# A change to a kernel

A Trainium2 kernel in Tile for eight cores. Each change is traced through the code before it is run; then its result is given, and at the end why.

## The inputs

From the reference program:

~~~python
D_MODEL = 1024
BATCH = 1
SEQ = 512
DEPTH = 2
GRID_W = 64
CTX_LEN = 256
HEAD_DIM = 64
NA_HEADS = 6
NA_WIN_R = 8
NA_WIN_C = 16
SG_GROUPS = 4
SG_CHUNK = 128
GQA_Q_HEADS = 6
GQA_KV_HEADS = 2
Q_BLOCK = 128
ROPE_THETA = 10000.0
D_A = NA_HEADS * HEAD_DIM
D_B = SG_GROUPS * HEAD_DIM
D_C = GQA_Q_HEADS * HEAD_DIM
D_MIX = D_A + D_B + D_C
D_KV_C = GQA_KV_HEADS * HEAD_DIM
IN_SIZES = (D_A, D_A, D_A, 2 * D_B, D_C, D_KV_C, D_KV_C)
D_IN = 3 * D_A + 2 * D_B + D_C + 2 * D_KV_C
D_FF = int(math.ceil(8 * D_MODEL / 3 / 256)) * 256
N_MOD = 6
ALPHA = (2 * DEPTH) ** 0.25
BETA = (8 * DEPTH) ** -0.25
LN_EPS = 1e-6
kernel_name = "hybrid_na_sgmlp_gqa_deepnorm_prefix"
_drawn_inputs = setup_float32
def setup_float32(seed: int = 0) -> dict:
    key = jax.random.key(0)
    ks = jax.random.split(key, 24)
    n = jax.random.normal
    f = jnp.float32
    return {
        "x": n(ks[0], (BATCH, SEQ, D_MODEL), f),
        "c": n(ks[1], (BATCH, D_MODEL), f),
        "ctx": n(ks[2], (BATCH, CTX_LEN, D_MODEL), f),
        "c_ctx": n(ks[3], (D_MODEL,), f),
        "w_mod": n(ks[4], (DEPTH, D_MODEL, N_MOD * D_MODEL), f) * (0.5 * D_MODEL ** -0.5),
        "b_mod": n(ks[5], (DEPTH, N_MOD * D_MODEL), f) * 0.02,
        "w_in": n(ks[6], (DEPTH, D_MODEL, D_IN), f) * D_MODEL ** -0.5,
        "rpb": n(ks[7], (DEPTH, NA_HEADS, 2 * NA_WIN_R - 1, 2 * NA_WIN_C - 1), f) * 0.02,
        "w_s": n(ks[8], (DEPTH, SG_GROUPS, SG_CHUNK, SG_CHUNK), f) * SG_CHUNK ** -0.5,
        "b_s": n(ks[9], (DEPTH, SG_GROUPS, SG_CHUNK), f) * 0.02,
        "g_sgu": 1.0 + 0.02 * n(ks[10], (DEPTH, D_B), f),
        "g_q": 1.0 + 0.02 * n(ks[11], (DEPTH, HEAD_DIM), f),
        "g_k": 1.0 + 0.02 * n(ks[12], (DEPTH, HEAD_DIM), f),
        "g_out": 1.0 + 0.02 * n(ks[13], (DEPTH, D_MIX), f),
        "w_o": n(ks[14], (DEPTH, D_MIX, D_MODEL), f) * (D_MIX ** -0.5 * BETA),
        "ln1_g": 1.0 + 0.02 * n(ks[15], (DEPTH, D_MODEL), f),
        "ln1_b": 0.02 * n(ks[16], (DEPTH, D_MODEL), f),
        "w_ffn_in": n(ks[17], (DEPTH, D_MODEL, 2 * D_FF), f) * D_MODEL ** -0.5,
        "w_ffn_out": n(ks[18], (DEPTH, D_FF, D_MODEL), f) * (D_FF ** -0.5 * BETA),
        "ln2_g": 1.0 + 0.02 * n(ks[19], (DEPTH, D_MODEL), f),
        "ln2_b": 0.02 * n(ks[20], (DEPTH, D_MODEL), f),
    }
def setup_float32(seed=0):
    import zlib
    import numpy as np
    out = dict(_drawn_inputs(seed))
    spreads = {}
    factors = {'b_mod': 3.26, 'rpb': 8.0, 'b_s': 8.0, 'g_sgu': 8.0, 'g_q': 8.0, 'g_k': 8.0, 'g_out': 8.0}
    for name, (base, spread) in spreads.items():
        noise = np.random.default_rng([zlib.crc32(name.encode()), seed]).standard_normal(out[name].shape)
        drawn = base * np.exp(spread * noise) if base else spread * noise
        out[name] = jnp.asarray(drawn.astype(out[name].dtype))
    for name, factor in factors.items():
        out[name] = (out[name] * factor).astype(out[name].dtype)
    return out
def setup_inputs():
    return {k: jnp.asarray(v).astype(jnp.bfloat16) for k, v in setup_float32(0).items()}
~~~

## The kernel

This version passes the check below. Parts that the changes do not touch are left out, as marked.

~~~python
import contextlib
import numpy as np
import concourse.bass as bass
from concourse import mybir
BF = mybir.dt.bfloat16
H = mybir.dt.float16
F32 = mybir.dt.float32
ALU = mybir.AluOpType
ACT = mybir.ActivationFunctionType
AX = mybir.AxisListType
G8 = [list(range(8))]
EPS = 1e-6
# ... lines 13 to 25 left out
def const_tables():
# ... lines 27 to 41 left out
    C = np.zeros((8, 96, 2, 2, 16), np.float32)
    S = np.zeros((8, 96, 2, 2, 16), np.float32)
    C[:, 64:] = 1.0
    C[:, :64, :, 0] = C[:, :64, :, 1] = cos.reshape(8, 64, 2, 16)
    S[:, :64, :, 0] = -sin.reshape(8, 64, 2, 16)
    S[:, :64, :, 1] = sin.reshape(8, 64, 2, 16)
    CS = np.stack([C.reshape(8, 96, 64), S.reshape(8, 96, 64)], 2)
    return J, mask, np.ascontiguousarray(CS)
def kernel(tc, ins, outs):
# ... lines 51 to 62 left out
    with (
        tc.sbuf_pool(name="cst", bufs=1) as cst,
        tc.sbuf_pool(name="wts", bufs=1) as wts,
        tc.sbuf_pool(name="act", bufs=1) as act,
        tc.sbuf_pool(name="wk", bufs=1) as wk,
        tc.psum_pool(name="psS", bufs=2) as psS,
        tc.psum_pool(name="psB", bufs=4) as psB,
        contextlib.ExitStack() as stack,
        contextlib.ExitStack() as stack2,
    ):
        def bank2(name):
            return psS.tile([128, 2, 512], F32, tag="S", name=name)
        def bank1(name, dt=F32):
            return psB.tile([128, 512 if dt == F32 else 1024], dt, tag="B", name=name)
        stack.enter_context(tc.manual_schedule(engines={mybir.EngineType.PE, mybir.EngineType.SP}))
        def gather(parts, stream=None):
            trig = []
            with tc.collective(replica_groups=G8, shared_outs=[p[0] for p in parts], sems=len(parts),
                               stream=stream) as cc:
                incs = []
                for (dst, src, pat), sem in zip(parts, cc.sems):
                    if pat is None:
                        incs.append(cc.remote_dma_broadcast_einops(dst, src, remote_sem=sem,
                                                                   rearrange="R P S F -> S P R F"))
                    else:
                        incs.append(cc.remote_dma_broadcast_einops(dst, src, remote_sem=sem, repeat=pat))
                    trig.append(cc.last_trigger)
                for (dst, src, pat), sem, inc in zip(parts, cc.sems, incs):
                    cc.wait_inc(sem, inc, acquire=[dst])
            return trig
        def after(dma, trig):
            tc.add_manual_dep(dma.ins, trig.ins.name, SYNC, reason="weights stream behind the exchange")
# ... lines 95 to 98 left out
        xtok = act.tile([96, 1024], BF, name="xtok", tag="big", bufs=5)
# ... lines 100 to 104 left out
        def load_wm(l, j):
            t = wts.tile([128, 8, 256], BF, name=f"wm{l}{j}", tag="wm", bufs=2)
# ... lines 107 to 112 left out
        def load_brow(l):
            ds = []
            for j in range(3):
                lj = l * 3 + j
                dst = brow[0][:] if lj == 0 else brow[1][2 * lj - 2:2 * lj, :]
                if lj:
                    ds.append(D.dma_start(out=dst, in_=ins["b_mod"][l, bass.ds(pid * 256 + j * 2048, 256)].rearrange(
# ... lines 120 to 160 left out
        def warm(bank, n):
            for _ in range(2 * n):
                mm(bank[:, 0:256], lhsT=ident[:], rhs=wz[:], start=True, stop=True)
        th = wk.tile([16, 2, 128], F32, tag="fa", bufs=2, name="th")
# ... lines 165 to 173 left out
        pt = bank1("pt", H)
# ... lines 175 to 178 left out
        def bias_cols(i):
            n = (2, 10)[i]
            pb = bank1(f"pb{i}", BF)
# ... lines 182 to 200 left out
        def mod_blocks(name, blocks, defer=False):
            nb = len(blocks)
            ps = bank1(f"pm{name}")
# ... lines 204 to 210 left out
            for bi, (l, j) in enumerate(blocks):
                c0 = l * 6 + j * 2
                ready = V.tensor_tensor(snd[:, bi * 2:bi * 2 + 2, :], pv[:, bi * 2:bi * 2 + 2, :],
                                bcol[:, c0:c0 + 2].unsqueeze(2).to_broadcast([128, 2, 2]), op=ALU.add)
            rcv = cst.tile([128, 8, nb * 4], F32, name=f"mr{name}")
            tr = gather([(rcv[:], snd[:].rearrange("p a v -> p (a v)"), "R p f -> S p R f")])
# ... lines 217 to 231 left out
        def load_small(l):
            ds = []
            ds.append(D.dma_start(out=wsr[0:64, l], in_=ins["w_s"][l, :, bass.ds(p2, 64), :].rearrange("g p q -> p g q")))
            ds.append(D.dma_start(out=wsr[64:96, l],
                                  in_=ins["w_s"][l, :, bass.ds(p4, 32), :].rearrange("g p q -> p g q")))
            with nc.allow_non_contiguous_dma(reason="small bias load"):
                ds.append(D.dma_start(out=bsr[0:64, l], in_=ins["b_s"][l, :, bass.ds(p2, 64)].rearrange("g p -> p g")))
                ds.append(D.dma_start(out=bsr[64:96, l], in_=ins["b_s"][l, :, bass.ds(p4, 32)].rearrange("g p -> p g")))
# ... lines 240 to 243 left out
        def ln_gen(u, n, name, box, bank=None, tg="", fine=False):
            sq = wk.tile([128, 8, n], BF, tag=f"sq{n}{tg}", name=f"sq{name}")
            V.tensor_tensor(sq[:], u, u, op=ALU.mult)
            yield
            st = bank(f"st{name}")[:, 0] if bank else bank1(f"st{name}")
# ... lines 249 to 251 left out
            for k in range(8):
                mm(sv[:, 1, :], lhsT=ones[:], rhs=sq[:, k], start=(k == 0), stop=(k == 7))
# ... lines 254 to 265 left out
            if fine:
                yield
            V.tensor_tensor(d[:], d[:], rs[:].unsqueeze(1).to_broadcast([128, 8, n]), op=ALU.mult)
            box.append(d[:])
        def postsum_gen(xin, ypsum, gE, n, name, box, bank=None, tg="", fine=False):
# ... lines 271 to 275 left out
            yield from ln_gen(u[:], n, name, box, bank, tg, fine)
# ... lines 277 to 285 left out
        def expand_mod(l, sc, sh, v):
            expand((f"m{sc}", l, v), mraw(l, sc, v))
            expand((f"m{sh}", l, v), mraw(l, sh, v))
# ... lines 289 to 291 left out
        def twonorm_gen(xdst, xin, ypsum, gE, n, ig, l, scE, shE, hdsts, name, bank=None, tg="", fine=False):
            box = []
            yield from postsum_gen(xin, ypsum, gE, n, name, box, bank, tg, fine)
            affine(xdst, box[0], (f"ln{ig // 2}g", l, 0), (f"ln{ig // 2}b", l, 0))
            if hdsts is not None:
                yield from ln_gen(xdst, n, f"h{name}", box, bank, tg, fine)
                affine(hdsts, box[1], scE, shE)
        def step(g):
            return next(g, StopIteration) is not StopIteration
        def fast(g):
            with tc.high_priority():
                return step(g)
        def lazy(g):
            while step(g):
                pass
        def drain(*gs):
            for g in gs:
                while fast(g):
                    pass
        biasb, wsx, wsc = [], [], []
        def bias_setup(l):
            pr_ = bank1(f"prr{l}", BF)
            tp(pr_[0:62, 0:24], rr[:, l, :], ident[0:24, 0:24])
            rT = cst.tile([62, 24], BF, name=f"rT{l}")
            V.tensor_copy(rT[:], pr_[0:62, 0:24])
            yield
            bb = cst.tile([128, 3, 8, 64], BF, name=f"bias{l}", tag="bias")
            biasb.append(bb)
            pbks = []
            for q in range(2):
                pbk = bank2(f"pbk{l}{q}")
                for ci in range(32):
                    cp = q * 32 + ci
                    mm(pbk[:, ci // 16, (ci % 16) * 24:(ci % 16) * 24 + 24],
                       lhsT=Jt[:, 63 - cp:127 - cp, :].rearrange("p x h -> p (x h)"), rhs=rT[:], start=True, stop=True)
                pbks.append(pbk)
                yield
            for q, pbk in enumerate(pbks):
                for b in range(2):
                    c0 = q * 32 + b * 16
                    V.tensor_tensor(
                        bb[:].rearrange("p a i c -> p (a i) c")[:, :, c0:c0 + 16],
                        pbk[:, b, 0:384].rearrange("p (c a) -> p a c", a=24),
                        maskt[:, c0:c0 + 16].unsqueeze(1).to_broadcast([128, 24, 16]), op=ALU.add)
                    yield
        h = act.tile([128, 8, 96], H, tag="h", bufs=2, name="h0")
        A.activation(bag[:, 2:3], bag[:, 1:2], ACT.Ln, bias=epsc[0:96])
        A.activation(bag[:, 3:4], bag[:, 2:3], ACT.Exp, scale=-0.5)
        xh0 = act.tile([96, 1024], H, tag="big", bufs=5, name="xh0")
        V.tensor_scalar(xh0[:], xtok[:], bag[:, 0:1], bag[:, 3:4], op0=ALU.subtract, op1=ALU.mult)
        pxh = bank1("pxh", H)
        warm(bank1("pwm"), 1)
        for k in range(8):
            tp(pxh[:, k * 96:(k + 1) * 96], xh0[:, k * 128:(k + 1) * 128], identh[0:96, 0:96])
        px = bank1("px", BF)
        for k in range(8):
            tp(px[:, k * 96:(k + 1) * 96], xtok[:, k * 128:(k + 1) * 128], ident[0:96, 0:96])
        xT = act.tile([128, 8, 96], H, tag="xT", bufs=2, name="xT0")
        xhT = wk.tile([128, 8, 96], H, tag="rB", bufs=2, name="xhT0")
        V.tensor_copy(xhT[:].rearrange("p k t -> p (k t)"), pxh[:, 0:768])
        cols_a()
        m0 = modg[0, 0]
        ks = 6
        for k in range(ks, 8):
            for v, (a, b) in enumerate(((0, 64), (64, 96))):
                A.activation(h[:, k, a:b], xhT[:, k, a:b], ACT.Identity, bias=m0[:, 0, v, k:k + 1], scale=m0[:, 1, v, k:k + 1])
        for half, op in ((1, ALU.mult), (0, ALU.add)):
            for v, (a, b) in enumerate(((0, 64), (64, 96))):
                V.tensor_tensor(h[:, 0:ks, a:b], (xhT if half else h)[:, 0:ks, a:b],
                                m0[:, half, v, 0:ks].unsqueeze(2).to_broadcast([128, ks, b - a]), op=op)
        A.copy(xT[:].rearrange("p k t -> p (k t)"), px[:, 0:768])
        ropeC, ropeS = [], []
        def rope_tables(l, e):
            rc = cst.tile([96, 8, 64], F32, name=f"rc{l}")
            rsn = cst.tile([96, 8, 64], F32, name=f"rsn{l}")
            ropeC.append(rc)
            ropeS.append(rsn)
            for i, (a, b) in ((1, (6, 8)), (0, (0, 6))):
                g8 = cst.tile([96, 2, 64], F32, name=f"g8{l}{i}", tag="g8", bufs=2)
                e.tensor_scalar(g8[:, 0, :], gqk[:, i, l, :], 1.0 if i else 0.125, None, op0=ALU.mult)
                gv4 = g8[:].rearrange("p w (a s f) -> p w a s f", a=2, s=2)
                for s in range(2):
                    e.tensor_copy(gv4[:, 1, :, s, :], gv4[:, 0, :, 1 - s, :])
                for t, w in ((rc, 0), (rsn, 1)):
                    e.tensor_tensor(t[:, a:b, :], CSt[:, w, :].unsqueeze(1).to_broadcast([96, b - a, 64]),
                                    g8[:, w, :].unsqueeze(1).to_broadcast([96, b - a, 64]), op=ALU.mult)
                yield
        tabs0 = rope_tables(0, V)
        step(tabs0)
        bdx = act.tile([128, 6, 128], H, name="bdx")
        bdc = act.tile([128, 3, 2, 64], H, name="bdc")
        P.memset(bdx[:], 0.0)
        P.memset(bdc[:], 0.0)
# ... lines 385 to 391 stand in the diff
                    next(g)
                except StopIteration as e:
                    return e.value
        def project_kv(*a):
            return drain_ret(kv_gen(*a))
        def kv_gen(l, p0, p1, name, gate=None, nw=0):
            w = win[l]
            n = p1 - p0
            pr_ = slice(p0, p1)
            if l not in gk:
                gk[l] = act.tile([128, 8, 4, 96], H, name=f"gk{l}", tag="gk")
                gvt[l] = act.tile([96, 8, 776], H, name=f"gv{l}", tag="gv")
            hh = h[:, :, p0:p1]
            tpos = dict(tile_position=(0, 64)) if p0 else {}
            pkv = bank1(f"pkv{name}")
            warm(pkv, nw)
            for k in range(8):
                mm(pkv[pr_, 0:256], lhsT=hh[:, k, :], rhs=w[:, k, 2048:2304], start=(k == 0), stop=(k == 7), **tpos)
            if p0 == 0:
# ... lines 411 to 422 stand in the diff
                                op=ALU.add)
# ... lines 424 to 431 stand in the diff
                    q5 = qk[pr_, 0:nh * 64].rearrange("p (h a s f) -> p (h a) s f", a=2, s=2, f=16)
                    t5 = t2[pr_, 0:nh * 64].rearrange("p (h a s f) -> p (h a) s f", a=2, s=2, f=16)
                    r5 = ropeS[l][pr_, h0:h1, :].rearrange("p h (a s f) -> p (h a) s f", a=2, s=2)
                    V.tensor_tensor(t5[:, :, s, :], q5[:, :, 1 - s, :], r5[:, :, s, :], op=ALU.mult)
                yield
                V.tensor_tensor(t1[pr_, 0:nh * 64], t1[pr_, 0:nh * 64], t2[pr_, 0:nh * 64], op=ALU.add)
                for a, b, dst in dsts:
                    V.tensor_tensor(dst, t1[pr_, a * 64:b * 64].rearrange("p (h c) -> p h c", c=64),
                                    ss[pr_, a:b].unsqueeze(2).to_broadcast([n, b - a, 64]), op=ALU.mult)
            rg = rope_gen(pkv[pr_, 0:128], 6, 8, [(0, 2, qr[pr_, 6:8, :])])
            step(rg)
            kT = wk.tile([128, 4, 96], H, tag=f"kT{p0}", name=f"kT{name}")
            pkz = bank1(f"pk{name}")
            for pr in range(3):
# ... lines 446 to 453 stand in the diff
            pvv = bank1(f"pvv{name}")
            for k in range(8):
# ... lines 456 to 461 stand in the diff
            if n == 96:
# ... lines 463 to 469 stand in the diff
        def project_q(l, p0, p1, name, qr, rope):
            project_qa(l, p0, p1, name)
            drain(project_qc(l, p0, p1, name, qr, rope))
        def project_qa(l, p0, p1, name):
            w = win[l]
            n = p1 - p0
            pr_ = slice(p0, p1)
            hh = h[:, :, p0:p1]
            if True:
                pqa = bank1(f"pqa{name}")
                for pr in range(3):
                    for k in range(8):
                        mm(pqa[:, pr * n:(pr + 1) * n], lhsT=w[:, k, pr * 128:(pr + 1) * 128],
                           rhs=hh[:, k, :], start=(k == 0), stop=(k == 7))
                qa3 = pqa[:, 0:3 * n].rearrange("p (a t) -> p a t", a=3)
                for hf in range(2):
                    r = slice(hf * 64, hf * 64 + 64)
                    A.activation(bdx[r, 0:3, hf:128:2], qa3[r, :, 0:64], ACT.Copy, scale=0.125)
                    if n == 96:
                        A.activation(bdc[r, :, 0, hf * 32:hf * 32 + 32], qa3[r, :, 64:96], ACT.Copy, scale=0.125)
        def project_qc(l, p0, p1, name, qr, rope):
            w = win[l]
            pr_ = slice(p0, p1)
            hh = h[:, :, p0:p1]
            if True:
                pqc = bank1(f"pqc{name}")
                for k in range(8):
                    mm(pqc[pr_, 0:384], lhsT=hh[:, k, :], rhs=w[:, k, 1664:2048], start=(k == 0), stop=(k == 7))
                yield from rope(pqc[pr_, 0:384], 0, 6, [(b * 3, b * 3 + 3, qr[pr_, 0:6, :].rearrange("p (a b) c -> p b a c", b=2)[:, b])
                                             for b in range(2)])
        def flip_q(l, p0, p1, name, qr):
            n = p1 - p0
            pr_ = slice(p0, p1)
            if True:
                pqt = bank1(f"pqt{name}", H)
                for i in range(3):
                    tp(pqt[:, i * n:(i + 1) * n], qr[pr_, 2 * i:2 * i + 2, :].rearrange("p a c -> p (a c)"),
                       identh[pr_, pr_])
                q3 = pqt[:, 0:3 * n].rearrange("p (a t) -> p a t", a=3)
                for hf in range(2):
                    r = slice(hf * 64, hf * 64 + 64)
                    V.tensor_copy(bdx[r, 3:6, hf:128:2], q3[r, :, 0:64])
                    if n == 96:
                        V.tensor_copy(bdc[r, :, 1, hf * 32:hf * 32 + 32], q3[r, :, 64:96])
        def project_z(l, p0, p1, name, vs, gate=None):
            w = win[l]
            n = p1 - p0
            pr_ = slice(p0, p1)
            hh = h[:, :, p0:p1]
            if True:
                z = wk.tile([96, 512], F32, tag="z", name=f"z{name}")
                z2 = wk.tile([96, 512], F32, tag="z2", name=f"z2{name}")
                z2s[l] = z2
                for a, b in ((256, 512), (0, 256)):
                    pz = bank1(f"pz{name}{a}")
                    for k in range(8):
                        mm(pz[pr_, a:b], lhsT=hh[:, k, :], rhs=w[:, k, 1152 + a:1152 + b], start=(k == 0), stop=(k == 7))
                    zz, z2z = z[pr_, a:b], z2[pr_, a:b]
                    A.copy(zz, pz[pr_, a:b])
                    A.activation(z2z, pz[pr_, a:b], ACT.Square)
                    yield
                    V.tensor_scalar(z2z, z2z, 0.044715, 1.0, op0=ALU.mult, op1=ALU.add)
                    V.tensor_tensor(z2z, z2z, zz, op=ALU.mult)
                    V.tensor_scalar(z2z, z2z, -25.0, None, op0=ALU.max)
                    yield
                    sigmoid(z2z, z2z, z2z, scale=1.5957691216057308)
                    yield
                    V.tensor_tensor(z2z, z2z, zz, op=ALU.mult)
                    if a:
                        bs_ = wk.tile([96, 6], F32, tag="bst", name=f"bst{name}")
                        V.bn_stats(bs_[pr_], z2z)
                        bg = wk.tile([96, 4], F32, tag="bag", name=f"bag{name}")
                        V.bn_aggr(bg[pr_, 0:2], bs_[pr_])
                        yield
                        A.activation(bg[pr_, 2:3], bg[pr_, 1:2], ACT.Ln, bias=epsc[pr_])
                        A.activation(bg[pr_, 3:4], bg[pr_, 2:3], ACT.Exp, scale=-0.5)
                        yield
                        vn = wk.tile([96, 256], H, tag="vn", name=f"vn{name}")
                        V.tensor_scalar(vn[pr_], z2z, bg[pr_, 0:1], bg[pr_, 3:4], op0=ALU.subtract, op1=ALU.mult)
                        V.tensor_tensor(vs[pr_, 520:776], vn[pr_], gsg[pr_, l, :], op=ALU.mult)
                        tr_s = gather([(gvt[l][pr_, :, 520:776], vs[pr_, 520:776], "R p f -> S p R f")], stream="sg")
                        if gate:
                            gate(tr_s)
                        yield
# ... lines 554 to 558 left out
        def load_ffn(l):
# ... lines 560 to 563 left out
            ds.append(D.dma_start(out=wfo[l][:, 0:2, :],
                                  in_=ins["w_ffn_out"][l, 0:256, :].rearrange("(k p) n -> p k n", p=128)))
            ds.append(D.dma_start(out=wfo[l][0:96, 2, :], in_=ins["w_ffn_out"][l, 256:352, :]))
            return ds
        def gate0(trig):
            ds = load_win(0, [(1664, 2048), (1408, 1664)])
            ds.append(D.dma_start(out=gsg[:], in_=ins["g_sgu"][:, :].unsqueeze(0).broadcast_to([96, NL, 256])))
            ds += load_win(0, [(1152, 1408)])
            ds += load_brow(0) + load_brow(1) + [load_wm(0, 1), load_wm(0, 2)] + load_vrow() + load_small(0)
            for d_ in ds:
                after(d_, trig[0])
        def gate_s(trig):
            global_tr.append(trig)
        global_tr = []
        vcol = cst.tile([128, 5, NL, 8], F32, name="vcol")
        def cols():
            pvv_ = bank1("pvv_", BF)
            tp(pvv_[:, 0:80], vrow[:], ident[0:80, 0:80])
            V.tensor_copy(vcol[:].rearrange("p a l k -> p (a l k)"), pvv_[:, 0:80])
        def spat_setup(l):
            wx = cst.tile([64, 2, 4, 64], BF, name=f"wsx{l}", tag="wsx")
            pwx = bank1(f"pwx{l}")
# ... lines 586 to 591 left out
            wsx.append(wx)
            if l == 0:
                wc = cst.tile([96, 4, 4, 32], BF, name=f"wsc{l}")
                pwc = bank1(f"pwc{l}")
# ... lines 596 to 601 left out
                wsc.append(wc)
        B0 = bias_setup(0)
        pj0 = project_kv(0, 0, 96, "j0", gate0, 4)
        drain(B0)
        project_qa(0, 0, 96, "j0")
        step(tabs0)
        z0 = project_z(0, 0, 96, "j0", pj0[2], gate_s)
        q0 = project_qc(0, 0, 96, "j0", pj0[0], pj0[1])
        def pv_(ob, PT, q0, qs, hd, u, l, tpos):
            vc0 = hd * 65 if u < 3 else 390 + (hd - 6) // 3 * 65
            for r in range(8):
                mm(ob, lhsT=PT[:, r, q0:q0 + qs[0]:qs[1]] if qs[1] > 1 else PT[:, r, q0:q0 + qs[0]],
                   rhs=gvt[l][:, r, vc0:vc0 + 65], start=(r == 0), stop=(r == 7), **tpos)
        def heads_of(u):
            return [(hf, 2 * u + hf if u < 3 else 6 + hf * 3 + (u - 3)) for hf in range(2)]
        def finish_gen(on, O, rows, c0, name):
            n = rows.stop - rows.start
            rden = wk.tile([96, 6], F32, tag="rden", bufs=2, name=f"rden{name}")
            Ov = O[rows, 0:390].rearrange("p (h c) -> p h c", c=65)
            V.reciprocal(rden[rows], Ov[:, :, 64])
            V.tensor_tensor(on[rows, c0:c0 + 384].rearrange("p (h c) -> p h c", c=64), Ov[:, :, 0:64],
                            rden[rows].unsqueeze(2).to_broadcast([n, 6, 64]), op=ALU.mult)
            yield
            yield from group_norm_gen(on, rows, c0, 384, name)
# ... lines 626 to 631 left out
        def group_norm_gen(on, rows, c0, width, name):
            junk = wk.tile([96, 384], BF, tag="junk", name=f"junk{name}")
            ssq = wk.tile([96, 2], F32, tag="ssq", bufs=2, name=f"ssq{name}")
            A.activation(junk[rows, 0:width], on[rows, c0:c0 + width], ACT.Square, accum_out=ssq[rows, 0:1])
            A.activation(ssq[rows, 1:2], ssq[rows, 0:1], ACT.Ln, scale=1.0 / width, bias=epsc[rows])
            A.activation(ssq[rows, 1:2], ssq[rows, 1:2], ACT.Exp, scale=-0.5)
            yield
            V.tensor_scalar(on[rows, c0:c0 + width], on[rows, c0:c0 + width], ssq[rows, 1:2], None, op0=ALU.mult)
        def attention_x(l, on, plan, nwarm=4):
# ... lines 641 to 643 left out
            def scores(u):
                ks = u if u < 3 else 3
                S = bank2(f"S{l}{u}")
                if u == 0:
                    warm(S[:, 0], nwarm)
                for b in range(2):
                    sp = S[:, b, 0:384]
                    mm(sp, lhsT=bdx[:, u, :], rhs=gk[l][:, b * 4:b * 4 + 4, ks, :], start=True, stop=(u >= 3))
# ... lines 652 to 654 left out
                Ss[u] = S
            def rowmax(u):
                mx = wk.tile([128, 1], F32, tag="mx", bufs=4, name=f"mx{l}{u}")
                V.tensor_reduce(mx[:], Ss[u][:, :, 0:384], axis=AX.XY, op=ALU.max, negate=True)
                mxs[u] = mx
            def expo(u):
                Pms[u] = wk.tile([128, 8, 96], H, tag="Pm", bufs=2, name=f"Pm{l}{u}")
                S, mx = Ss[u], mxs[u]
                A.activation(Pms[u][:].rearrange("p (b r) c -> p b (r c)", b=2), S[:, :, 0:384], ACT.Exp, bias=mx[:])
            def flip(u):
                pT = bank1(f"pT{l}{u}", H)
# ... lines 666 to 668 left out
            def unload(u, on_dve):
                PTs[u] = wk.tile([96, 8, 128], H, tag="PT", bufs=2, name=f"PT{l}{u}")
                (V.tensor_copy if on_dve else A.copy)(PTs[u][:].rearrange("p r q -> p (r q)"), pTs[u][0:96, :])
            def values(u):
                if u % 3 == 0:
                    Os[u // 3] = bank1(f"O{l}{u}")
# ... lines 675 to 679 left out
            for op in plan:
                if not isinstance(op, str):
                    op()
                elif op[0] == "C":
                    unload(int(op[1]), op[2] == "d")
                elif op[0] == "W":
                    nwb[0] += 1
                    warm(bank1(f"wb{l}{nwb[0]}"), int(op[1]))
                elif op[0] == "N":
                    step(fin[int(op[1])])
                else:
                    dict(S=scores, M=rowmax, E=expo, F=flip, V=values)[op[0]](int(op[1]))
        def attention_c(l, on):
# ... lines 693 to 695 left out
            def scores(gi):
                S = bank2(f"Sc{l}{gi}")[:, 0]
                for ui in range(2):
                    u = gi * 2 + ui
                    mm(S[ui * 64:ui * 64 + 64, 0:256], lhsT=bdc[:, u % 3, u // 3, :],
                       rhs=gk[l][:, :, u if u < 3 else 3, 64:96], start=True, stop=True, tile_position=(0, ui * 64))
                mx = wk.tile([128, 1], F32, tag="mx", bufs=4, name=f"mxc{l}{gi}")
                V.tensor_reduce(mx[:], S[:, 0:256], axis=AX.X, op=ALU.max, negate=True)
                A.activation(pc[gi][:, :, 64:96], S[:, 0:256].rearrange("p (r c) -> p r c", c=32), ACT.Exp, bias=mx[:])
            def flip(gi):
                pT = psS.tile([128, 2, 1024], H, tag="S", name=f"pTc{l}{gi}")[:, 0]
                for r in range(8):
                    tp(pT[0:96, r * 128:(r + 1) * 128], pc[gi][:, r, :], identh[:])
                PTs[gi] = wk.tile([96, 8, 128], H, tag="rB", bufs=2, name=f"PTc{l}{gi}")
# ... lines 710 to 717 left out
            yield
            flip(0)
            yield
            scores(1)
            values(0)
            yield
            flip(1)
            yield
            scores(2)
            values(1)
            yield
            flip(2)
            finish_heads(on, O2[:, 0], rows, 0, f"c{l}0")
            yield
# ... lines 732 to 734 left out
        def spat_in(l, rows):
            if rows.start == 0:
                vx = wk.tile([64, 2, 256], H, tag="vx", name=f"vx{l}")
                V.tensor_copy(vx[:], gvt[l][0:64, bass.ds((pidv // 2) * 2, 2), 520:776])
            else:
                vx = wk.tile([96, 4, 256], H, tag="vx", name=f"vcx{l}")
                V.tensor_copy(vx[64:96], gvt[l][64:96, bass.ds((pidv // 4) * 4, 4), 520:776])
            vin[l, rows.start] = vx
        def spatial(l, on, rows):
# ... lines 744 to 746 left out
            pmx = bank1(f"pmx{l}{rows.start}")
# ... lines 748 to 764 left out
            V.tensor_tensor(on[rows, 384:640], ms[rows], z2s[l][rows, 0:256], op=ALU.mult)
            group_norm(on, rows, 384, 256, f"s{l}{rows.start}")
        def merge_gen(l, on, rows, xin, dst, box, name, nw=0):
            n = rows.stop - rows.start
            v = rows.start // 64
            poT = bank1(f"poT{name}", H) if v == 0 else psS.tile([128, 2, 1024], H, tag="S", name=f"poT{name}")[:, 0]
            oT = wk.tile([128, 8, 64], H, tag="oT", name=f"oT{name}")
            if v == 0:
                py = [bank1(f"py{name}{b}") for b in range(2)]
# ... lines 774 to 776 left out
            wb = bank2(f"warm{name}")[:, 0] if nw else None
            for ka, kb in ((0, 5), (5, 8)) if v else ((0, 3), (3, 5), (5, 8)):
                for k in range(ka, kb):
                    if k == 3 and v == 0:
                        warm(bank1(f"wo{name}"), 3)
# ... lines 782 to 784 left out
                yield
# ... lines 786 to 789 left out
            warm(wb, nw // 2)
            h2 = act.tile([128, 2, 8, 32], H, tag="h2", bufs=2, name=f"h2{name}")
            np_ = n // 32
            def half(i):
                ts = slice(i * 32, i * 32 + 32)
                yv = [(b * 4, b * 4 + 4, py[b][:, 0:4 * n].rearrange("p (k t) -> p k t", k=4)[:, :, ts]) for b in range(2)]
                yield from twonorm_gen(dst[:, :, ts], xin[:, :, ts], yv, mcol(l, 2, v, 32), 32, 1, l, ("m4", l, v),
                                       ("m3", l, v), h2[:, i], f"{name}{i}", bank2 if v else None,
                                       "b" if i else "")
                t = act.tile([128, 8, 8, 32], H, tag="big", bufs=5, name=f"hall{name}{i}")
                box.append((t, gather([(t[:].rearrange("p r k t -> p r (k t)"), h2[:, i].rearrange("p k t -> p (k t)"),
                                        "R p f -> S p R f")], stream=f"h{i}")))
            subs = [half(i) for i in range(np_)]
            while subs:
                for g in list(subs):
                    if step(g):
                        warm(wb, nw // 2)
                        yield
                    else:
                        subs.remove(g)
            if v == 0:
                warm(wb if nw else bank1(f"wm{name}"), 9 if nw else 5)
        yrs, tr_y = {}, {}
        def ffn_in(l, hall, f, gT, name):
            m = FT[f]
            ab = bank1(f"ab{name}{f}")
# ... lines 816 to 819 left out
            ac = wk.tile([128, 256], F32, tag="fa", bufs=2, name=f"fa{name}{f}")
            V.tensor_scalar(ac[0:m], ab[0:m, 0:256], -40.0, None, op0=ALU.max)
            sg = wk.tile([128, 256], F32, tag="fs", bufs=2, name=f"fs{name}{f}")
# ... lines 823 to 825 left out
        def ffn_out(l, gT, name):
            ys = act.tile([128, 8, 8, 32], H, tag="big", bufs=5, name=f"ys{name}")
            for d2 in range(4):
                py = bank1(f"pf{name}{d2}")
# ... lines 830 to 837 left out
                if d2 == 1:
                    yield
            yr = act.tile([128, 8, 256], H, tag="big", bufs=5, name=f"yr{name}")
            tr_y[name] = gather([(yr[:], ys[:].rearrange("p s d t -> p s (d t)"), None)], stream="y")
            yrs[name] = yr
        gTs = {}
        def ffn_plan(l, srcs, plan, outs_):
            for op in plan:
                if not isinstance(op, str):
                    op() if callable(op) else step(op)
                elif op[0] == "o":
                    if op[1] not in outs_:
                        outs_[op[1]] = ffn_out(l, gTs[l, op[1]], f"{op[1]}{l}")
                    step(outs_[op[1]])
                else:
                    if op[1] == "0":
                        gTs[l, op[0]] = wk.tile([128, 3, 256], BF, tag="gT", bufs=2, name=f"gT{op[0]}{l}")
                    if True:
                        ffn_in(l, srcs[op[0]](), int(op[1]), gTs[l, op[0]], f"{op[0]}{l}")
        def post_gen(l, i, dst, x1, name, hdst=None, fine=False):
            sl = slice(i * 32, i * 32 + 32)
            ps = bank1(f"ysum{name}")
            for r in range(8):
                mm(ps[:, 0:256], lhsT=identh[:], rhs=yrs[name][:, r, :], start=(r == 0), stop=(r == 7))
            yv = [(0, 8, ps[:, 0:256].rearrange("p (k t) -> p k t", k=8))]
            yield from twonorm_gen(dst[:, :, sl], x1[:, :, sl], yv, mcol(l, 5, i // 2, 32), 32, 3, l,
                                   ("m1", l + 1, i // 2), ("m0", l + 1, i // 2),
                                   hdst[:, :, sl] if hdst is not None else None, f"q{name}", fine=fine)
        XR, CR = slice(0, 64), slice(64, 96)
        ons = act.tile([96, 1024], H, name="ons", tag="ons")
        mods_b_cols = None
        def mods_b():
            bias_cols(1)
            nonlocal mods_b_cols
            tr, mods_b_cols, _ = mod_blocks("b", [(0, 1), (0, 2)], True)
            ds = load_wo(0) + load_ffn(0) + load_small(1) + load_rr(1) + [load_wm(1, 0), load_wm(1, 1)]
            for d_ in ds:
                after(d_, global_tr[0][0])
        def late_setup():
            cols()
            spat_setup(0)
        stack2.close()
        Q, Z = lambda: step(q0), lambda: step(z0)
        attention_x(0, ons, [
            "S0", "M0", "E0", "S1", "M1", "E1", "W4", "F0", "C0d", "S2", "M2", "E2", "F1", "C1a", "W1", "V0", Q, Z, "W1",
            "F2", "C2d", "V1", Q, Z, Z, Q, "W2", Z, Z, Z, "V2", "W1", lambda: flip_q(0, 0, 96, "j0", pj0[0]), mods_b, "W3",
            "S3", "M3", "E3", "S4", "M4", "E4", Z, "N2", "N2", "N2", "W1", "F3", "C3a", "S5", "M5", "E5", Z, "W1", "V3", "F4",
            "C4d", Z, "W2", "V4", Z, late_setup, "F5", "C5a", lambda: spat_in(0, XR), "W1", "V5",
            lambda: spatial(0, ons, XR), "N5", "N5", "N5"])
        mods_b_cols()
        expand_ln(0, 0)
        expand_mod(0, 4, 3, 0)
        expand_mod(0, 4, 3, 1)
        expand_ln(0, 1)
        x1 = act.tile([128, 8, 96], H, tag="x1", name="x10")
        hx, hc = [], []
        def chain_x():
            yield from merge_gen(0, ons, XR, xT[:, :, XR], x1[:, :, XR], hx, "x0")
        def chain_c():
            yield from attention_c(0, ons)
            spatial(0, ons, CR)
            yield
            yield from merge_gen(0, ons, CR, xT[:, :, CR], x1[:, :, CR], hc, "c0")
        X, C = chain_x(), chain_c()
        nx = 0
        while fast(X):
            nx += 1
            if nx < 4 or nx % 2 == 0:
                step(C)
        for d_ in load_win(1, [(384, 768), (2048, 2304), (768, 1152), (0, 384), (1664, 2048), (1152, 1664)]):
            after(d_, hx[1][1][0])
        xN = act.tile([128, 8, 96], H, tag="xT", bufs=2, name="xT1")
        h1 = act.tile([128, 8, 96], H, tag="h", bufs=2, name="h1")
        def mods_c():
            mod_blocks("c", [(1, 0), (1, 1)])
            expand_mod(1, 1, 0, 0)
            expand_mod(1, 1, 0, 1)
            after(load_wm(1, 2), hx[1][1][0])
        def late_wo():
            wo1 = load_wo(1)
            after(wo1[0], hc[0][1][0])
            after(wo1[1], hc[0][1][0])
        FC = lambda: fast(C)
        outs_ = {}
        bs1 = bias_setup(1)
# ... lines 923 to 929 stand in the diff
        kv_done = []
# ... lines 931 to 967 stand in the diff
        expand_mod(1, 4, 3, 0)
        expand_ln(1, 1)
        on2 = act.tile([96, 1024], H, name="on2", tag="ons")
# ... lines 971 to 977 stand in the diff
        hx = []
        drain(merge_gen(1, on2, XR, xN[:, :, XR], x2[:, :, XR], hx, "x1o", 4))
        allw = wts.tile([128, 8, 2304], BF, name="allw", tag="win")
        xF = act.tile([128, 8, 64], H, tag="xT", bufs=2, name="xF")
        def final(i, nm):
            sl = slice(i * 32, i * 32 + 32)
            yield from post_gen(1, i, xF, x2, nm)
            yield
            pf = bank1(f"pfin{i}", H)
            for k in range(8):
                tp(pf[0:32, k * 128:(k + 1) * 128], xF[:, k, sl], identh[:])
            fin = act.tile([32, 1024], BF, name=f"fin{i}", tag="big", bufs=5)
            V.tensor_copy(fin[:], pf[0:32, :])
            allx = allw[0:32, :, i * 1024:(i + 1) * 1024]
            gather([(allx, fin[:], "R p f -> S p R f")], stream="o")
            D.dma_start(out=out[0].rearrange("(r i p) d -> i p r d", p=32, i=2)[i], in_=allx)
        Pa = final(0, "a1")
        ffn_plan(1, dict(a=lambda: hx[0][0], b=lambda: hx[1][0]), [
            "a0", "a1", "a2", "b0", "b1", "oa", "b2", "oa", "ob", "ob"], {})
        Pb = final(1, "b1")
        fast(Pa)
        fast(Pa)
        warm(bank1("wf1"), 4)
        fast(Pb)
        drain(Pa)
        warm(bank1("wf2"), 2)
        drain(Pb)
~~~

## The check

Each version is built for the chip and then run in the instruction-level simulator with its race detector on. The run must end, and the outputs must be finite and agree with the reference within bounds. A version can fail by a data race, a semaphore race, a deadlock, NaN or inf, wrong values, a read of memory that it has not written, or a refusal by the build. The simulator fills memory that was never written with NaN and refuses most reads of bytes that still belong to an earlier tile. Tile gives a tile its slot at its first write; tiles of one tag take their slots in the order in which the code first writes them, while other ready work may be reordered; a deadlock over slots is found when the kernel is built. The race detector takes semaphore waits and drains, with what follows from them, as order. Queue order serves between TensorE's matmuls and transposes, except in the row-tile case below; on another engine it does not order a compute instruction's write after an earlier compute instruction's read, whatever the distance. It also counts as data races, when nothing orders them, two engines on one PSUM bank and 32-partition quadrant, reads included; two matmuls from different row tiles of one tiling mode into one bank and quadrant; and two Pool instructions in which different Q7 cores both read or both write the same 16 partitions, the cores being counted from each operand's start partition. A wait on an engine's compute instruction covers its earlier compute instructions. Most reads of SBUF or PSUM bytes last written under another tensor's name are refused, padding included.

## Change 1, to the kernel above

~~~diff
--- before.py
+++ after.py
@@ -385,7 +385,7 @@
         pc = [act.tile([128, 8, 96], H, name=f"pc{i}") for i in range(3)]
         for t in pc:
             P.memset(t[:], 0.0)
-        gk, gvt, z2s, sh = {}, {}, {}, {}
+        gk, gvt, z2s, sh, pjs = {}, {}, {}, {}, {}
         def drain_ret(g):
             while True:
                 try:
@@ -411,12 +411,12 @@
                 sh[l] = (wk.tile([96, 8, 64], H, tag="qr", name=f"qr{name}"),
                          wk.tile([96, 776], H, tag="vs", name=f"vs{name}"))
             qr, vs = sh[l]
-            sfx = "c" if p0 else ""
             def rope_gen(src, h0, h1, dsts):
                 nh = h1 - h0
-                qk = wk.tile([96, 384 if p0 == 0 else 128], F32, tag="rB" + sfx, bufs=2, name=f"qk{name}{h0}")
+                sfx = "c" if p0 else "k" if h0 else ""
+                qk = wk.tile([96, nh * 64], F32, tag="rB" + sfx, bufs=2, name=f"qk{name}{h0}")
                 A.copy(qk[pr_, 0:nh * 64], src)
-                sq = wk.tile([96, 384 if p0 == 0 else 128], F32, tag="rB" + sfx, bufs=2, name=f"qsq{name}{h0}")
+                sq = wk.tile([96, nh * 64], F32, tag="rB" + sfx, bufs=2, name=f"qsq{name}{h0}")
                 A.activation(sq[pr_, 0:nh * 64], src, ACT.Square)
                 ss = wk.tile([96, 8], F32, tag="qss" + sfx, name=f"qss{name}{h0}")
                 V.tensor_reduce(ss[pr_, 0:nh], sq[pr_, 0:nh * 64].rearrange("p (h c) -> p h c", c=64), axis=AX.X,
@@ -424,8 +424,8 @@
                 yield
                 A.activation(ss[pr_, 0:nh], ss[pr_, 0:nh], ACT.Ln, scale=1.0 / 64, bias=epsc[pr_])
                 A.activation(ss[pr_, 0:nh], ss[pr_, 0:nh], ACT.Exp, scale=-0.5)
-                t1 = wk.tile([96, 384 if p0 == 0 else 128], F32, tag="rA" + sfx, bufs=2, name=f"t1{name}{h0}")
-                t2 = wk.tile([96, 384 if p0 == 0 else 128], F32, tag="rA" + sfx, bufs=2, name=f"t2{name}{h0}")
+                t1 = wk.tile([96, nh * 64], F32, tag="rA" + sfx, bufs=2, name=f"t1{name}{h0}")
+                t2 = wk.tile([96, nh * 64], F32, tag="rA" + sfx, bufs=2, name=f"t2{name}{h0}")
                 V.tensor_tensor(t1[pr_, 0:nh * 64], qk[pr_, 0:nh * 64],
                                 ropeC[l][pr_, h0:h1, :].rearrange("p h c -> p (h c)"), op=ALU.mult)
                 for s in range(2):
@@ -446,8 +446,9 @@
                 for k in range(8):
                     mm(pkz[:, pr * n:(pr + 1) * n], lhsT=w[:, k, 384 + pr * 128:384 + (pr + 1) * 128],
                        rhs=hh[:, k, :], start=(k == 0), stop=(k == 7))
-            yield
-            drain(rg)
+            pjs[name] = qr, rope_gen, vs
+            yield
+            step(rg)
             A.copy(kT[:, 0:3, 0:n], pkz[:, 0:3 * n].rearrange("p (a t) -> p a t", a=3))
             vaug = vs[:, 0:520].rearrange("p (h c) -> p h c", c=65)
             V.memset(vaug[pr_, :, 64:65], 1.0)
@@ -456,6 +457,8 @@
                 mm(pvv[pr_, 0:384], lhsT=hh[:, k, :], rhs=w[:, k, 768:1152], start=(k == 0), stop=(k == 7), **tpos)
             A.copy(vaug[pr_, 6:8, 0:64], pkv[pr_, 128:256].rearrange("p (h c) -> p h c", c=64))
             A.copy(vaug[pr_, 0:6, 0:64], pvv[pr_, 0:384].rearrange("p (h c) -> p h c", c=64))
+            yield
+            drain(rg)
             pkt = bank1(f"pkt{name}", H)
             tp(pkt[:, 0:n], qr[pr_, 6:8, :].rearrange("p a c -> p (a c)"), identh[pr_, pr_])
             V.tensor_copy(kT[:, 3, 0:n], pkt[:, 0:n])
@@ -463,7 +466,7 @@
                 kp = (gk[l][:].rearrange("p r a t -> p r (a t)"), kT[:].rearrange("p a t -> p (a t)"), "R p f -> S p R f")
             else:
                 kp = (gk[l][:, :, :, p0:p1], kT[:, :, 0:n], "R p a t -> S p R a t")
-            trig = gather([kp, (gvt[l][pr_, :, 0:520], vs[pr_, 0:520], "R p f -> S p R f")], stream="kv")
+            trig = gather([kp, (gvt[l][pr_, :, 0:520], vs[pr_, 0:520], "R p f -> S p R f")], stream=f"kv{p0}")
             if gate:
                 gate(trig)
             return qr, rope_gen, vs
@@ -923,7 +926,7 @@
         Pa, Pb = post_gen(0, 0, xN, x1, "a0", h1), post_gen(0, 1, xN, x1, "b0", h1, True)
         ffn_plan(0, dict(a=lambda: hx[0][0], b=lambda: hx[1][0], c=lambda: hc[0][0]), [
             C, "a0", C, "a1", "a2", FC, lambda: drain(rope_tables(1, P)), "b0", FC, "b1", FC, "oa", mods_c, FC, "b2", FC,
-            "oa", lambda: drain(C), "ob", "ob", late_wo, Pa, lambda: warm(bank1("wfc"), 3), "c0", "c1", Pa,
+            "oa", lambda: drain(C), "ob", "ob", late_wo, Pa, lambda: warm(bank1("wfc"), 3), "c0", "c1", Pa, bs1,
             lambda: mod_blocks("d", [(1, 2)]), "c2", Pb, lambda: drain(Pa)], outs_)
         h = h1
         Pc = post_gen(0, 2, xN, x1, "c0", h1, True)
@@ -931,37 +934,46 @@
         kvx = kv_gen(1, 0, 64, "x1", None)
         stack3 = contextlib.ExitStack()
         stack3.enter_context(tc.manual_schedule(engines={mybir.EngineType.DVE, mybir.EngineType.Activation}))
-        ffn_plan(0, {}, ["oc", Pb, "oc", Pb, bs1], outs_)
+        ffn_plan(0, {}, ["oc", "oc"], outs_)
         for d_ in load_ffn(1):
             after(d_, tr_y["c0"][0])
         h = h1
         step(Pb)
         step(bs1)
         step(bs1)
+        step(Pb)
+        step(Pb)
         step(bs1)
-        lazy(Pb)
         warm(bank1("wq0"), 2)
         step(Pc)
-        step(bs1)
+        lazy(Pb)
         warm(bank1("wq1"), 2)
         step(Pc)
         step(bs1)
         step(Pc)
         step(kvx)
+        step(bs1)
         step(Pc)
-        pjx = drain_ret(kvx)
+        step(kvx)
         project_qa(1, 0, 64, "x1")
+        pjx = pjs["x1"]
         q1 = project_qc(1, 0, 64, "x1", pjx[0], pjx[1])
         z1 = project_z(1, 0, 64, "x1", pjx[2], lambda tr: after(tr[0], kv_done[0][1]))
-        warm(bank1("wq2"), 2)
         lazy(Pc)
-        project_kv(1, 64, 96, "c1", kv_done.append, 2)
         step(q1)
+        kvc = kv_gen(1, 64, 96, "c1", kv_done.append, 1)
+        step(kvc)
+        drain(kvx)
+        step(kvc)
+        drain(kvc)
+        step(q1)
+        drain(q1)
+        step(z1)
+        flip_q(1, 0, 64, "x1", pjx[0])
         drain(bs1)
         step(z1)
         spat_setup(1)
-        step(q1)
-        drain(q1)
+        step(z1)
         step(z1)
         stack3.close()
         expand_ln(1, 0)
@@ -971,7 +983,7 @@
         Q, Z = lambda: step(q1), lambda: step(z1)
         with tc.manual_schedule(engines={mybir.EngineType.DVE, mybir.EngineType.Activation}):
             attention_x(1, on2, [
-                "S0", "M0", "S1", "E0", lambda: flip_q(1, 0, 64, "x1", pjx[0]), Z, "M1", Z, Z, Z, "E1", "F0", "C0d", "S2", "F1", "M2", "C1a", "V0", "E2", "S3", "F2", "M3",
+                "S0", "M0", "S1", "E0", Z, "M1", Z, "E1", "F0", "C0d", "S2", "F1", "M2", "C1a", "V0", "E2", "S3", "F2", "M3",
                 Z, "C2d", "V1", "E3", Z, "S4", "V2", "N2", "M4", "F3", Z, "C3a", "N2", "E4", "S5", "N2", Z, "F4", "M5", "C4d",
                 "V3", "E5", "F5", "V4", "C5a", lambda: spat_in(1, XR), "V5", "N5", lambda: spatial(1, on2, XR), "N5", "N5"])
         x2 = act.tile([128, 8, 96], H, tag="x1", name="x11")
~~~

### Trace

1. The hunks, in order.
   - `pjs` is added as a dictionary.
   - In `rope_gen`, `sfx` moves inside: "c" for p0=64, "k" for h0=6, "" otherwise. Tiles become `[96, nh * 64]`, with new tags rBk, rAk and qssk.
   - In `kv_gen`, `pjs[name]` is set before the first yield, `drain(rg)` becomes `step(rg)`, and a second `yield` plus `drain(rg)` stand before `pkt`.
   - The gather's stream becomes `f"kv{p0}"`.
   - The layer-0 FFN plan gains `bs1` after the second `Pa`.
   - The layer-1 lead-in reorders Pb, Pc, bs1, kvx, kvc, q1 and z1 and moves `flip_q` up. It touches psB (4 banks), psS (2 double banks), bdx, qr and vs.
   - The attention plan of layer 1 loses the `flip_q` entry and two `Z`.

2. Widths of the rope tiles. For h0=6, nh=2 gives 128 columns, and every access stops at `nh * 64` = 128. For h0=0, nh=6 gives 384. For p0=64 only h0=6 is used, so "c" keeps 128. New slots are 2×512 B for rBk, 2×512 B for rAk and a small qssk, a little over 2 KiB per partition. The pool total cannot be formed from the printed lines.

3. Can reads find unwritten bytes? `qk[pr_, 0:nh*64]` is written by `A.copy(..., src)`, `sq` by `ACT.Square`, `ss[pr_, 0:nh]` by the reduce, and t1 and t2 by three products. t2 is filled by s=0 and s=1, both 16-wide halves. All of these precede `t1 + t2`, over the same rows, so each byte has a writer under its own name.

4. Trips of `rg`. `rope_gen` has two yields. `step(rg)` before `kT` makes qk, sq and ss. The second `step(rg)` makes Ln, Exp, t1 and t2. `drain(rg)` writes `qr[pr_, 6:8, :]`. The reader `tp(pkt[:, 0:n], qr[pr_, 6:8, :]...)` follows that drain, so qr is complete in code order and Tile puts the semaphore.

5. Trips of `kv_gen`. There are two yields. In layer 0, `project_kv` runs `drain_ret` to the return, so `pj0` still holds (qr, rope_gen, vs). In layer 1, kvx takes step, step and drain. `pjx = pjs["x1"]` comes after the first step, which set it. kvc takes step, step and drain, and `kv_done.append` runs in that last drain. z1's gate reads `kv_done[0][1]` only at its gather, which is its sixth step and lies later in the attention plan.

6. Does q's rope overlap k's on one slot? `step(q1)` runs while kvx still owes `t1`, `t2` and `ss`. q uses rB, rA and qss, k uses rBk, rAk and qssk, and c uses rBc, rAc and qssc. Each pair has two buffers for two tiles. With the old shared tag q's `ss` would have waited on a later reader; the new line `sfx = "c" if p0 else "k" if h0 else ""` prevents that.

7. psB slots under fixed PE, DVE and ACT order. kvx step 1 takes pkv and pk. A Pc step may then take a statistics bank, and kvx step 2 takes pvv: four at most. pk is read by `A.copy(kT...)` before pvv in code, and pkv and pvv are read before the yield. pqa then finds free slots. Next come pqc (read at once by copy and Square), pkvc, pkc, pktx and pvvc. pkvc's last read comes after pvvc's write, and that set is four banks, with pkc read before pvvc. No tile needs a fifth slot before its last reader.

8. psS slots. bs1's steps are rT (now in the plan), pbk0, pbk1 and then four bias quarters. The two pbk tiles hold both slots until `drain(bs1)`. In between, Pb and Pc pass no `bank`, so they use `bank1`; kv, q, z and `flip_q` use `bank1` too. spat_setup follows `drain(bs1)`. The earlier psS users sit in C, emptied by `lambda: drain(C)` before bs1's first step. The quarters run at the third `step(bs1)` after stack3, then one each around Pc and kvx, and the last in `drain(bs1)`, before S0. The bias is whole when scores read it.

9. Pc starts before Pb ends. Pb is built with `fine=True`; by the printed lines each ln_gen yields after sq and before the product. Four steps (one in the plan, three here) bring it to the last yield, with `d * rs` and the affine left. Pc's first step writes the ysum bank, u and sq32. Pb's second sq is already read by its ones-matmuls. Pc's d and rs come only after `lazy(Pb)`. Lines 249 to 251, 254 to 265 and 271 to 275 are left out, so the tags of u and d cannot be read. If a hidden yield left Pb's sq pending, its release would hang on PE work that does not need Pc's sq, so that alone forms no cycle.

10. Is h1 written before use? kvx reads columns 0:64, from Pa (`drain(Pa)`) and Pb (`lazy(Pb)`), both before `step(kvx)`. kvc reads 64:96, from Pc, and `lazy(Pc)` stands before kvc's first step. q1 and z1 use 0:64.

11. vs and qr are shared by x and c. kvx's gather reads `vs[0:64, 0:520]`; kvc writes rows 64:96; z1 writes columns 520:776. These bytes are disjoint. `flip_q` reads qr[0:64, 0:6] after `drain(q1)`. It writes `bdx[r, 3:6, ...]`, whose layer-0 readers are attention_x(0), and S3 to S5 of layer 1 come later. With n=64 it leaves bdc alone, and attention_c no longer runs.

12. Separate streams. kv0 writes `gk[1][:, :, :, 0:64]` and `gvt[1][0:64]`; kv64 writes columns 64:96 and rows 64:96. The destinations are disjoint, and each gather takes its own `cc.sems` with its own `wait_inc`. Streams h0 and h1 already run side by side in the same way. How a stream allots semaphores is not printed.

13. PSUM rows. pktx transposes from row 0 and pktc from row 64, into different tiles. The Trainium skill's PSUM page warns that different row tiles must not reach one bank at the same time. If pktc reuses pktx's slot, it waits for `V.tensor_copy(kT[:, 3, 0:n], ...)`, which itself waits for pktx's transpose, so the two are ordered by semaphores.

14. Z count. Formerly two steps plus four early Z; now four steps plus two. The second Z of the plan is the sixth step, the gather, as formerly, and the rest of the plan matches. `"oc", "oc"` keep yr c0 ahead of Pc's read.

15. Weighing. No fault follows from the printed lines. The riskiest access is q1's rope starting while kvx's is open, closed by the new `sfx` tags; next is Pc entering before Pb ends, closed by Pc's d coming after `lazy(Pb)`. What remains open is unseen tags, the 2 KiB of space and the stream's machinery. The forecast is a pass.

Verdict before the run: it passes the check (chance of passing: 77 in 100).

### Result

The version passed the check.

## Why change 1 passed

A near version deadlocked:

~~~text
concourse.bass_interp.DeadlockException: Deadlock detected!
Tile qssx10_2524 (needed by I-2525, InstTensorReduce from kernel.py::422) is waiting for a slot of tag 'qss' of pool 'wk' (bufs=1); all of that tag's slots are held by qssx16_2403.
If the tiles on a line above must be live at the same time, raise bufs= for their tag or give some of them another tag.
Core 0, ins I-2542, InstTensorReduce from kernel.py::422 deadlocked waiting for instruction I-2525, InstTensorReduce from kernel.py::422 to start in instruction I-2542
Core 0, ins I-2569, InstTensorTensor from kernel.py::437 deadlocked waiting for instruction I-2542, InstTensorReduce from kernel.py::422 to start in instruction I-2569
[cut]
~~~

From that version to this one:

~~~diff
--- before.py
+++ after.py
@@ -412,10 +412,10 @@
                          wk.tile([96, 776], H, tag="vs", name=f"vs{name}"))
             qr, vs = sh[l]
-            sfx = "c" if p0 else ""
             def rope_gen(src, h0, h1, dsts):
                 nh = h1 - h0
-                qk = wk.tile([96, 384 if p0 == 0 else 128], F32, tag="rB" + sfx, bufs=2, name=f"qk{name}{h0}")
+                sfx = "c" if p0 else "k" if h0 else ""
+                qk = wk.tile([96, nh * 64], F32, tag="rB" + sfx, bufs=2, name=f"qk{name}{h0}")
                 A.copy(qk[pr_, 0:nh * 64], src)
-                sq = wk.tile([96, 384 if p0 == 0 else 128], F32, tag="rB" + sfx, bufs=2, name=f"qsq{name}{h0}")
+                sq = wk.tile([96, nh * 64], F32, tag="rB" + sfx, bufs=2, name=f"qsq{name}{h0}")
                 A.activation(sq[pr_, 0:nh * 64], src, ACT.Square)
                 ss = wk.tile([96, 8], F32, tag="qss" + sfx, name=f"qss{name}{h0}")
@@ -425,6 +425,6 @@
                 A.activation(ss[pr_, 0:nh], ss[pr_, 0:nh], ACT.Ln, scale=1.0 / 64, bias=epsc[pr_])
                 A.activation(ss[pr_, 0:nh], ss[pr_, 0:nh], ACT.Exp, scale=-0.5)
-                t1 = wk.tile([96, 384 if p0 == 0 else 128], F32, tag="rA" + sfx, bufs=2, name=f"t1{name}{h0}")
-                t2 = wk.tile([96, 384 if p0 == 0 else 128], F32, tag="rA" + sfx, bufs=2, name=f"t2{name}{h0}")
+                t1 = wk.tile([96, nh * 64], F32, tag="rA" + sfx, bufs=2, name=f"t1{name}{h0}")
+                t2 = wk.tile([96, nh * 64], F32, tag="rA" + sfx, bufs=2, name=f"t2{name}{h0}")
                 V.tensor_tensor(t1[pr_, 0:nh * 64], qk[pr_, 0:nh * 64],
                                 ropeC[l][pr_, h0:h1, :].rearrange("p h c -> p (h c)"), op=ALU.mult)
~~~

The easiest place to break was the overlap of two ropes in layer 1. `step(q1)` now runs after the second `step(kvx)` but before `drain(kvx)`. At that point k's `ss` still awaits its last reader, the multiply by `ss[pr_, a:b]`, which `drain(kvx)` emits. DVE and Activation are under `manual_schedule`, so code order is queue order there.

The line that keeps it right is `sfx = "c" if p0 else "k" if h0 else ""`: k's statistics live in `qssk`, q's in `qss`.

The near version computed `sfx` once per `kv_gen`, empty for both. Its message shows the result: `qssx10` waits for tag 'qss' (bufs=1), held by `qssx16`. I-2542 waits for I-2525 to start, and I-2569 for I-2542. These are likely the c reduce and one of k's closing DVE operations, queued behind q's reduce in the order `step(q1)`, `step(kvc)`, `drain(kvx)`. The holder's last reader therefore stands behind the waiter.

That k's tile still holds the only `qss` slot comes from the message; that its last reader is yet to come, and the fixed order, come from the code. The split also separates `rB` and `rA`, which the message does not name. Tile found the cycle, so nothing reached a chip.

The trace in hindsight. The forecast was right. Step 6 decided it: it set q's `ss` against the later reader of k's `ss` and named the new `sfx`; the near version's message confirms that sentence. Steps 4 and 5 supply the needed counts of trips.

Step 8 is false in one detail: the two `pbk` tiles do not both hold their slots until `drain(bs1)`. The first is last read by the second bias quarter, before the first `step(kvx)`, so only the second is held that long; the conclusion stands. Step 6 is loose: at `step(q1)` kvx has already written `t1`, `t2` and `ss` and owes only the closing add and multiply that read them, and its two buffers hold for the `rB` and `rA` tags, while each `qss` tag has one. Recounted and right: four `Pb` steps before Pc, seven yields in `bias_setup`, z1's gather in its sixth step, and 2 × 512 + 2 × 512 + 32 = 2080 bytes of new slots.

Step 9 rested on left-out lines of `ln_gen` and `postsum_gen`, step 12 on unprinted stream machinery, and step 2 could not total the pool. The pass settles all three for the check: the build found space and no slot cycle, and the detector no race.

To carry over. When a generator is split so that another instance of it starts before the first ends on an engine in fixed order, check for each tag they share whether the later instance's first write needs a slot whose last reader is queued behind it. Count the tags with the default single buffer first.
